# A change to a kernel

A Trainium2 kernel in raw Bass. Each change is traced through the code before it is run; then its result is given, and at the end why.

## The inputs

From the reference program:

~~~python
D_MODEL = 1024
BATCH = 1
SEQ = 256
DEPTH = 2
D_FF = 2816
EPS = 1e-6
FOURIER_GROUPS = 8
FOURIER_GROUP_DIM = 128
FOURIER_WIDTH = FOURIER_GROUPS * FOURIER_GROUP_DIM
DIL_PAIRS = ((128, 1), (512, 4), (2048, 16))
DIL_HEADS_PER_GROUP = 2
DIL_HEAD_DIM = 64
DIL_HEADS = DIL_HEADS_PER_GROUP * len(DIL_PAIRS)
DIL_WIDTH = DIL_HEADS * DIL_HEAD_DIM
DIL_OUT_WIDTH = DIL_HEADS_PER_GROUP * DIL_HEAD_DIM
DIFF_HEADS = 4
DIFF_HEAD_DIM = 64
DIFF_QK_WIDTH = DIFF_HEADS * 2 * DIFF_HEAD_DIM
DIFF_V_DIM = 2 * DIFF_HEAD_DIM
DIFF_V_WIDTH = DIFF_HEADS * DIFF_V_DIM
SUBLN_EPS = 1e-5
Q_BLOCK = 128
IN_WIDTH = FOURIER_WIDTH + 3 * DIL_WIDTH + 2 * DIFF_QK_WIDTH + DIFF_V_WIDTH
N_BRANCHES = 3
NUM_BUCKETS = 32
MAX_DISTANCE = 1024
N_BIAS_HEADS = DIL_HEADS + DIFF_HEADS
NEG_INF = -1e30
DEPTH_2 = 1
MOBA_HEADS = 8
MOBA_HEAD_DIM = 128
MOBA_WIDTH = MOBA_HEADS * MOBA_HEAD_DIM
MOBA_BLOCK = 256
MOBA_TOPK = 3
MOBA_QCHUNK = 32
ROPE_DIM = MOBA_HEAD_DIM // 4
ROPE_THETA = 500000.0
def setup_inputs(seed=0):
    out = dict(first_inputs(seed))
    for name, value in second_inputs(seed + 1).items():
        if name != "x":
            out[name + "_2"] = value
    return out
def setup_inputs(seed=0):
    import zlib
    import numpy as np
    out = dict(_drawn_inputs(seed))
    spreads = {}
    factors = {}
    for name, (base, spread) in spreads.items():
        noise = np.random.default_rng([zlib.crc32(name.encode()), seed]).standard_normal(out[name].shape)
        drawn = base * np.exp(spread * noise) if base else spread * noise
        out[name] = jnp.asarray(drawn.astype(out[name].dtype))
    for name, factor in factors.items():
        out[name] = (out[name] * factor).astype(out[name].dtype)
    return out
~~~

## The kernel

This version passes the check below. Parts that the changes do not touch are left out, as marked.

~~~python
import math
from contextlib import ExitStack
import concourse.bass as bass
from concourse import mybir
import numpy as np
F32 = mybir.dt.float32
U32 = mybir.dt.uint32
I32 = mybir.dt.int32
F32R = mybir.dt.float32r
ALU = mybir.AluOpType
ACT = mybir.ActivationFunctionType
AX = mybir.AxisListType
P = 128
TOK = 256
TT = TOK // P
D = 1024
DC = D // P
LAYERS = 2
D_FF = 2816
FF_TILES = D_FF // P
UNIT = DC * P
TILE_UNITS = 3
TILE = TILE_UNITS * UNIT
RING = 4
# ... lines 25 to 42 left out
OUTS = DC // 2
# ... lines 44 to 51 left out
MOE_RING = DC
EXPERT_TILES = EXPERTS * DC + 4
EXTRA = 4
PLACES = MOE_RING + EXTRA
# ... lines 56 to 59 left out
CAP = 64
PASSES = TOK // CAP
# ... lines 62 to 69 left out
STARTS = (0, 69, 138)
# ... lines 71 to 87 left out
EXTRA1 = K2_ROUTER
AFTER_EXTRA1 = EXTRA1 + TILE
AT_X, AT_KONST1, AT_SMALL, AT_MOD, AT_MODGAIN, AT_COLS, AT_KONST, AT_CPAD, AT_LP, AT_LPALL = (
    0, 2048, 3328, 3392, 3440, 3456, 3568, 3960, 4216, 4272)
AT_BIAS, AT_RING, AT_UNITS, AT_HS, AT_REST = 4384, 9504, 21792, 29984, 34080
SBUF_BASE, SBUF_FLOATS = 16512, 53208
def build(nc, stream, experts, x_in, konst_in, ada_in, c_in, layer_in, lam_in, cols_in, relb_in, onehot_in, konst1_in,
          konst2_in, norm_in, bias_rows, out):
    with ExitStack() as ctx:
        def sb(name, at, shape, dt=F32):
            assert at + math.prod(shape[1:]) <= SBUF_FLOATS, name
            return nc.alloc_sbuf_tensor_at(name, shape, dt, offset=SBUF_BASE + 4 * at)
        def rest(name, at, *shape, dt=F32):
            return sb(name, AT_REST + at, [P, *shape], dt)
        def sem(name):
            return ctx.enter_context(nc.semaphore(name))
        x = sb("x", AT_X, [P, DC, TOK])
        small = sb("small", AT_SMALL, [P, 64])
        mod = sb("mod", AT_MOD, [P, ADA])
        modgain = sb("modgain", AT_MODGAIN, [P, 2 * DC])
        cols = sb("cols", AT_COLS, [P, COLS])
        konst = sb("konst", AT_KONST, [P, KONST])
        both_gain = sb("both_gain", AT_LP, [P, DC])
        both_weight = sb("both_weight", AT_LP + DC, [P, DC])
        both_square = sb("both_square", AT_LP + 2 * DC, [P, DC])
        lp_all = sb("lp_all", AT_LPALL, [P, LAYERS, LP])
        konst1 = sb("konst1", AT_KONST1, [P, KONST1])
        bias = sb("bias", AT_BIAS, [P, BIAS_HEADS, TT, TOK])
        konst2 = sb("konst2", AT_BIAS, [P, KONST2])
        ring = sb("ring", AT_RING, [P, RING, TILE])
        u_hi = [sb(f"u_hi{i}", AT_UNITS + 2 * i * UNIT, [P, UNIT], F32R) for i in range(BUFS)]
        u_lo = [sb(f"u_lo{i}", AT_UNITS + (2 * i + 1) * UNIT, [P, UNIT], F32R) for i in range(BUFS)]
        hs = sb("hs", AT_HS, [P, DC, 2, TOK], F32R)
        h = rest("h", 0, DC, TOK)
        sq = rest("sq", 0, DC, TOK)
        std = rest("std", 2048, 4 * TOK)
        rstd = rest("rstd", 3072, 4 * TOK)
        sqsum = rest("sqsum", 3840, TOK)
        h_raw = rest("h_raw", 4096, DC, TOK)
        sq_plain = rest("sq_plain", 6144, DC, TOK)
        lamv = rest("lamv", 3328, LAYERS, 4 * DH)
        lamt = rest("lamt", 2304, 4 * DH)
        lam_terms = rest("lam_terms", 2560, 2, DH)
        vecs = rest("vecs", 8192, 4, VEC)
        relb = rest("relb", 10240, BIAS_HEADS)
        onehot = rest("onehot", 14592, 4, VEC)
        x_tok = rest("x_tok", 0, TT, D)
        gu = rest("gu", 4096, 4, 2, TOK)
        acts = rest("acts", 6144, 4, 2, TOK, dt=F32R)
        qk = rest("qk", 4096, QK_CHUNKS, TOK)
        vc = rest("vc", 7680, TT, 512)
        vb = rest("vb", 8704, TT, 384)
        a_tok = rest("a_tok", 9472, TT, D)
        S = [rest(f"S{i}", 11520 + 768 * i, 768) for i in range(3)]
        C_MAX, C_SUM, C_REC = (8, 10, 28), (12, 14, 30), (24, 26, 59)
        PT = rest("PT", 13824, 2, 768)
        oc = rest("oc", 15360, DIFF_HEADS, TOK)
        ocs = rest("ocs", 16384, DIFF_HEADS, 2, TOK, dt=F32R)
        obs = rest("obs", 1024, 2, TOK, dt=F32R)
        ada_w = [rest(f"ada_w{i}", 8192 + i * TILE, ADA_COLS, D) for i in range(3)]
        c_rows = rest("c_rows", 8192 + 3 * TILE, D)
        fours = rest("fours", 4096, FOURIER_GROUPS, 2, TOK, dt=F32R)
        dft1 = rest("dft1", 8192, 2, TOK)
        fraw = rest("fraw", 11520, 2, 2, TOK)
        fsin = rest("fsin", 12544, 2, 2, P)
        sg = rest("sg", 8192, 2, 3, TOK)
        mraw = rest("mraw", 9728, 2, TOK)
        ms = rest("ms", 10240, DC, 2, TOK, dt=F32R)
        mqk = rest("mqk", 4096, 16, TOK)
        mv = rest("mv", 8192, TT, D)
        mS = [rest(f"mS{i}", 10240 + 384 * i, 384) for i in range(3)]
        mPT = rest("mPT", 11392, 2, 384)
        gqk = rest("gqk", 12288, 2 * GLA_HEADS, TOK)
        oas = rest("oas", 14528, HEADS, 2, TOK, dt=F32R)
        off = sb("off", AT_KONST1, [P, GLA_HEADS, P])
        glow = sb("glow", AT_KONST1 + 1024, [P, TOK])
        lg = rest("lg", 4096, GLA_HEADS, TOK)
        acc = rest("acc", 4096, TT, GLA_HEADS, P)
        bcum = rest("bcum", 5120, GLA_HEADS * TOK)
        gtmp = rest("gtmp", 6144, GLA_HEADS * TOK)
        expd = rest("expd", 7168, GLA_HEADS * TOK)
        gv = rest("gv", 8192, TT, D)
        gr = rest("gr", 10240, DC, TOK)
        qkd = [rest(f"qkd{i}", 2048 * i, 2 * GLA_HEADS, TOK) for i in range(2)]
        go = rest("go", 12288, DC, TOK)
# ... lines 173 to 180 stand in the diff
        lgt = rest("lgt", 4544, TT, EXPERTS)
        sels = rest("sels", 4608, TT, TOPK, EXPERTS)
        fullest = rest("fullest", 4864, 1)
        flagf = rest("flagf", 4872, PASSES - 1)
        sq_six = rest("sq_six", 14528, TOK)
# ... lines 186 to 193 stand in the diff
        gate_rows = rest("gate_rows", 12832, D)
        gate_half = rest("gate_half", 13856, D // 2)
        exl = rest("exl", 15040, TT, EXPERTS)
        wt = rest("wt", 15104, TT, 4, EXPERTS)
        total = rest("total", 15360, EXPERTS)
        top8 = rest("top8", 15392, TT, 8)
        topi = rest("topi", 15408, TT, 8, dt=U32)
        topf = rest("topf", 15424, TT, TOPK)
        topsum = rest("topsum", 15432, TT)
        neg_max = rest("neg_max", 15440, TT)
        route_w = sb("route_w", AT_CPAD, [P, DC, EXPERTS])
        shift_w = sb("shift_w", AT_BIAS + AFTER_EXTRA1, [P, EXPERTS])
        fold = sb("fold", AT_BIAS + AFTER_EXTRA1 + 40, [P, EXPERTS])
        flags = sb("flags", AT_BIAS + AFTER_EXTRA1 + 32, [P, PASSES], I32)
# ... lines 208 to 225 stand in the diff
        ystd = small[:, 44:46]
        yrec = small[:, 46:48]
        rtok = small[:, 16:18]
        osum = small[:, 48:56]
        ps = ctx.enter_context(nc.psum_tensor("ps", [P, 8, 512], F32))
        ident = konst[:, K_ID:K_ID + P]
        ones = konst[:, K_ONES:K_ONES + P]
        ones_tok = konst[:, K_ONES:K_ONES + TOK]
        eps_col = {EPS1: konst[:, K_EPS:K_EPS + 1], EPS2: konst[:, K_EPS + 1:K_EPS + 2]}
        one_col = konst[:, K_EPS + 2:K_EPS + 3]
        eps_both = konst[:, K_EPS + 3:K_EPS + 4]
        dseq = konst1[:, K1_DSEQ:K1_DSEQ + 2 * TOK].rearrange("p (a b) -> p a b", b=TOK)
        dch = konst1[:, K1_DCH:K1_DCH + 2 * P].rearrange("p (a b) -> p a b", b=P)
        count_up = konst2[:, K2_IOTA:K2_IOTA + 2 * CAP]
        before = konst2[:, K2_BEFORE:K2_BEFORE + P]
        router = konst2[:, K2_ROUTER:K2_ROUTER + DC * EXPERTS].rearrange("p (a b) -> p a b", b=EXPERTS)
        brouter = konst2[:, K2_BROUTER:K2_BROUTER + EXPERTS]
        bout = konst2[:, K2_BOUT:K2_BOUT + D]
        causal = konst2[:, K2_CAUSAL:K2_CAUSAL + 384]
        cosT = konst2[:, K2_COS:K2_COS + TOK]
        sinT = konst2[:, K2_SIN:K2_SIN + TOK]
        rotT = konst2[:, K2_ROT:K2_ROT + ROT]
        glaw = konst2[0:RANK, K2_GLAW:K2_GLAW + 512]
        RAW_LEVEL = len(LEVELS)
        def level_count(v):
            return 3 + v * TT
        def level_banks(v):
            return 0 if v == RAW_LEVEL + 1 else 4 if v == len(LEVELS) else 2 * ((v + 1) % 2)
        def level_mask(i):
            return konst2[:, K2_LEVEL + i * P:K2_LEVEL + (i + 1) * P]
        SSUM, DOWN = 2, 4
        FIRST_VALUES, SECOND_VALUES = (4, 5, 6, 7), (2, 3, 5, 7)
        VEC_BANKS = (2, 3, 4, 5)
        FSUM = 7
        SECOND_OUT = (0, 1, 6, 7)
        BIAS_BANKS = (5, 3, 4, 7)
        LAST_BANKS = ((6, 7), (2, 5))
        tile_landed = [sem(f"tile_landed{i}") for i in range(RING)]
        unit_started, unit_hi, unit_lo = sem("unit_started"), sem("unit_hi"), sem("unit_lo")
        ada_landed = [sem(f"ada_landed{i}") for i in range(3)]
        ada_made = sem("ada_made")
        moe_landed = [sem(f"moe_landed{i}") for i in range(RING, PLACES)]
        moe_used = sem("moe_used")
        konst_landed, tokens_moved, par_landed = sem("konst_landed"), sem("tokens_moved"), sem("par_landed")
        rel_landed, konst1_landed, konst2_landed = sem("rel_landed"), sem("konst1_landed"), sem("konst2_landed")
        c_landed, c_ready = sem("c_landed"), sem("c_ready")
        lam_landed = sem("lam_landed")
        xt_ready = sem("xt_ready")
        vec_ready, vec_taken = sem("vec_ready"), sem("vec_taken")
        rows_written, bias_landed = sem("rows_written"), sem("bias_landed")
        x_ready = sem("x_ready")
        sq_ready, ssum_ready, std_ready = sem("sq_ready"), sem("ssum_ready"), sem("std_ready")
        sqsum_ready = sem("sqsum_ready")
        h_hi, h_ready, rstd_ready = sem("h_hi"), sem("h_ready"), sem("rstd_ready")
        h2_made, h2_hi, h2_ready = sem("h2_made"), sem("h2_hi"), sem("h2_ready")
        rtok_ready, rtok_taken = sem("rtok_ready"), sem("rtok_taken")
        qk_ready = sem("qk_ready")
        qk_taken, gates_scaled = sem("qk_taken"), sem("gates_scaled")
        gate_ready, gate_moved, up_ready, up_moved = sem("gate_ready"), sem("gate_moved"), sem("up_ready"), sem("up_moved")
        gu_scaled, silu_ready, act_ready = sem("gu_scaled"), sem("silu_ready"), sem("act_ready")
        act_made = sem("act_made")
        down_done = sem("down_done")
        proj_ready, proj_taken = sem("proj_ready"), sem("proj_taken")
        logits_ready, scores_made, max_ready = sem("logits_ready"), sem("scores_made"), sem("max_ready")
        exp_ready, probs_ready = sem("exp_ready"), sem("probs_ready")
        pt_ready, pt_taken = sem("pt_ready"), sem("pt_taken")
        ob_ready, ob_hi, ob_taken = sem("ob_ready"), sem("ob_hi"), sem("ob_taken")
        oc_ready, oc_taken = sem("oc_ready"), sem("oc_taken")
        oa_ready, oa_hi, oa_taken = sem("oa_ready"), sem("oa_hi"), sem("oa_taken")
        osq_ready, ossum_ready, ostd_ready = sem("osq_ready"), sem("ossum_ready"), sem("ostd_ready")
        oc_made, oc_turned, oc_hi, yc_ready = sem("oc_made"), sem("oc_turned"), sem("oc_hi"), sem("yc_ready")
        lamdot_ready, lamexp_ready = sem("lamdot_ready"), sem("lamexp_ready")
        dft1_ready, dft1_taken = sem("dft1_ready"), sem("dft1_taken")
        dft2_ready, sines_taken, four_made = sem("dft2_ready"), sem("sines_taken"), sem("four_made")
        four_hi, four_ready = sem("four_hi"), sem("four_ready")
        gates_ready, sig_ready, ys_ready = sem("gates_ready"), sem("sig_ready"), sem("ys_ready")
        merged_made, merged_hi, merged_ready = sem("merged_made"), sem("merged_hi"), sem("merged_ready")
        out_ready = sem("out_ready")
        rot_ready, roped = sem("rot_ready"), sem("roped")
        z_ready, zb_ready, sp_ready = sem("z_ready"), sem("zb_ready"), sem("sp_ready")
# ... lines 306 to 308 left out
        go_made, go_hi, gla_ready = sem("go_made"), sem("go_hi"), sem("gla_ready")
        base_ready, base_taken, route_ready, route_taken = sem("base_ready"), sem("base_taken"), sem("route_ready"), sem("route_taken")
        squares_ready = sem("squares_ready")
        topexp_ready, picks_made = sem("topexp_ready"), sem("picks_made")
        htok_ready, htok_taken = sem("htok_ready"), sem("htok_taken")
        ranks_ready, flags_ready = sem("ranks_ready"), sem("flags_ready")
        bias_sums_ready, ybias_taken = sem("bias_sums_ready"), sem("ybias_taken")
        place_ready, xg_ready, xg_taken = sem("place_ready"), sem("xg_ready"), sem("xg_taken")
        placeT_ready, placeT_taken = sem("placeT_ready"), sem("placeT_taken")
        hid_ready, htok_copied, turned = sem("hid_ready"), sem("htok_copied"), sem("turned")
        glu_ready, esig_ready, eact_ready = sem("glu_ready"), sem("esig_ready"), sem("eact_ready")
        eout_taken = sem("eout_taken")
        scat_ready, scat_added = sem("scat_ready"), sem("scat_added")
        diag_ready, rows_ready, rows_taken, bout_scaled = sem("diag_ready"), sem("rows_ready"), sem("rows_taken"), sem("bout_scaled")
        xtok_copied, y_made, passes_ended = sem("xtok_copied"), sem("y_made"), sem("passes_ended")
        row_landed, y_weighed, half_squared = sem("row_landed"), sem("y_weighed"), sem("half_squared")
        out_made, y_scaled = sem("out_made"), sem("y_scaled")
        dve_step = sem("dve_step")
        class Steps:
            def __init__(self, eng, sem):
                self.eng, self.sem, self.base, self.k = eng, sem, 0, 0
            def __call__(self, ins):
                ins.then_inc(self.sem, 1)
                self.k += 1
                self.eng.wait_ge(self.sem, self.base + self.k)
        def unit_count(l, k, g=0):
            return l * LU + g * 12 + (k + 1)
        def buffer_of(l, k):
            return k % BUFS if l == LAYERS else layer_buffer(k)
        def place_of(l, k):
            return STARTS[l] + k // TILE_UNITS, k % TILE_UNITS
        def f_count(l, f, i, g=0):
            return l * (2 * FF_TILES) + g * 4 + (f * FF_TILES + i + 1)
        def landed_count(t, g=0):
            return (g + (t // RING + 1)) * 16
        def raw_unit(l, k):
            t, pos = place_of(l, k)
            return ring[:, t % RING, pos * UNIT:(pos + 1) * UNIT]
        IN_PART, OUT_PART = slice(0, 2 * DC * P), slice(2 * DC * P, TILE)
        LAST_STARTED = LAYERS * LU + SU + 4
        STREAMED = (STARTS[LAYERS] + ST) // RING
        def place_landed(place):
            return tile_landed[place] if place < RING else moe_landed[place - RING]
        def in_rows(r, i):
            return slots[(r * DC + i) % PLACES][:, IN_PART]
        def out_rows(p, g, r, i):
            if isinstance(p, int) and isinstance(g, int) and (p, g, r * DC + i + 4) == (0, 0, PLACES):
                return early_columns[:, :]
            return slots[(r * DC + i + 4) % PLACES][:, OUT_PART]
        def wait_tile(eng, p, g, r, i):
            place, n = (r * DC + i) % PLACES, (r * DC + i) // PLACES + 1
            if place < RING:
                n += STREAMED
            if isinstance(p, int) and isinstance(g, int) and (p, g, r * DC + i) == (0, 0, PLACES):
                eng.wait_ge(row_landed, 16)
            eng.wait_ge(place_landed(place), (p * (SLOT_USES if place < MOE_RING else EXTRA_USES) + g * (TURNS * DC // PLACES) + n) * 16)
        block = ctx.enter_context(nc.Block())
        @block.sync
        def _(sp):
            sp.dma_start(konst[:, :], konst_in).then_inc(konst_landed, 16)
            sp.dma_start(x_tok[:, :, :], x_in.rearrange("(t p) d -> p t d", p=P)).then_inc(tokens_moved, 16)
            sp.dma_start(lp_all[:, :, :], layer_in).then_inc(par_landed, 16)
            sp.dma_start(ring[:, 0, 0:UNIT], stream[0][:, 0:UNIT]).then_inc(par_landed, 16)
            sp.dma_start(relb[0:BUCKETS + 1], relb_in).then_inc(rel_landed, 16)
            sp.dma_start(onehot[0:BUCKETS + 1], onehot_in).then_inc(rel_landed, 16)
            sp.dma_start(cols[:, :], cols_in).then_inc(rel_landed, 16)
            sp.dma_start(ring[:, 0, UNIT:TILE], stream[0][:, UNIT:TILE]).then_inc(tile_landed[0], 16)
            for s in range(1, RING):
                sp.dma_start(ring[:, s, :], stream[s]).then_inc(tile_landed[s], 16)
            sp.dma_start(lamv[:, :, :], lam_in).then_inc(lam_landed, 16)
            def wait_free(l, t):
                sp.wait_ge(unit_lo, unit_count(l, min((t + 1) * TILE_UNITS, SU if l == LAYERS else LU) - 1))
            for t in range(RING, STARTS[LAYERS] + RING):
                l = 1 if t - RING >= STARTS[1] else 0
                wait_free(l, t - RING - STARTS[l])
                sp.dma_start(ring[:, t % RING, :], stream[t]).then_inc(tile_landed[t % RING], 16)
            def load(place, t, part=slice(0, TILE)):
                sp.dma_start(slots[place][:, part], experts[t][:, part]).then_inc(place_landed(place), 16)
            for t in range(RING, ST):
                wait_free(LAYERS, t - RING)
                place = (STARTS[LAYERS] + t) % RING
                sp.dma_start(ring[:, place, :], stream[STARTS[LAYERS] + t]).then_inc(tile_landed[place], 16)
# ... lines 391 to 396 stand in the diff
            first_expert_tile(0)
            sp.wait_ge(gates_ready, LAYERS * DC + DC)
            first_expert_tile(4)
            sp.wait_ge(ys_ready, LAYERS * DC + DC)
            load(MOE_RING, MOE_RING)
            sp.wait_ge(merged_ready, LAYERS * DC + DC)
            load(MOE_RING + 2, MOE_RING + 2)
            for j in range(1, RING):
                wait_free(LAYERS, ST - RING + j)
                first_expert_tile(j)
            sp.wait_ge(out_ready, LAYERS * OUTS + 3)
            first_expert_tile(6)
            sp.wait_ge(unit_started, LAST_STARTED)
# ... lines 410 to 417 stand in the diff
                    sp.wait_ge(moe_used, p * (EXPERTS * DC) + t + (1 - PLACES - 4))
                    load(place, t)
                for t in range(PLACES, PLACES + 4):
                    sp.wait_ge(hid_ready, p * (EXPERTS * DC) + (t - PLACES) + 1)
                    load(t % PLACES, t, IN_PART if isinstance(p, int) and t == PLACES else slice(0, TILE))
                for t in range(PLACES + 4, 2 * PLACES):
                    load_after_out(t, t % PLACES)
                with sp.Fori(1, EXPERTS * DC // (2 * PLACES)) as h:
                    for j in range(2 * PLACES):
                        load_after_out(h * (2 * PLACES) + j, j % PLACES)
                for t in range(EXPERTS * DC // (2 * PLACES) * (2 * PLACES), EXPERTS * DC):
                    load_after_out(t, t % PLACES)
                for t in range(EXPERTS * DC, LAST_TILE):
                    sp.wait_ge(moe_used, p * (EXPERTS * DC) + t + (1 - PLACES - 4))
                    load(t % PLACES, t, OUT_PART)
            expert_pass(0)
            sp.wait_ge(moe_used, PLACES - 3)
            sp.dma_start(norm_rows[:, :], norm_in.to_broadcast([P, D])).then_inc(row_landed, 16)
            sp.wait_ge(flags_ready, 1)
            again = sp.value_load(flags[0:1, 1:2], min_val=0, max_val=1)
            with sp.If(again > 0):
                with sp.Fori(1, PASSES) as p:
                    needed = sp.value_load(flags[0:1, bass.ds(p, 1)], min_val=0, max_val=1)
                    with sp.If(needed > 0):
                        for j in range(PLACES):
                            sp.wait_ge(moe_used, p * (EXPERTS * DC) + (j + 1 - MOE_RING if j < MOE_RING else 0))
                            first_expert_tile(j)
                        expert_pass(p)
            for t, made in enumerate((y_scaled, out_made)):
                sp.wait_ge(made, 1)
                sp.dma_start(out[t * P:(t + 1) * P, :], y_tok[:, t, :]).then_inc(tokens_moved, 16)
            sp.wait_ge(tokens_moved, (1 + TT) * 16)
        @block.gpsimd
        def _(pool):
            pool.wait_ge(tile_landed[0], 16)
            pool.dma_start(konst1[:, :], konst1_in).then_inc(konst1_landed, 16)
            pool.dma_start(c_rows[:, :], c_in.to_broadcast([P, D])).then_inc(c_landed, 16)
            for g in range(4):
                heads = slice(2 * g, 2 * g + 2) if g < DIL_GROUPS else slice(2 * g, BIAS_HEADS)
                pool.wait_ge(vec_taken, g + 1)
                n = heads.stop - heads.start
                pool.dma_start(bias_rows[heads], vecs[heads, g, :].unsqueeze(1).to_broadcast([n, P, VEC])).then_inc(rows_written, 16)
            pool.wait_ge(rows_written, 4 * 16)
            for qt in range(TT):
                skew = bass.AP(bias_rows.tensor, (TOK - 1) - qt * P,
                               [[VEC - 1, P], [P * VEC, BIAS_HEADS], [1, TOK]])
                pool.dma_start(bias[:, :, qt, :], skew).then_inc(bias_landed, 16)
            def condition_tiles(w):
                if w % 2:
                    pool.wait_ge(out_ready, (w // 2 + 1) * OUTS)
                if w > 0:
                    pool.wait_ge(ada_made, w * WINDOW_TILES * ADA_COLS)
                if w % 2:
                    pool.dma_start(c_rows[:, :], c_in.to_broadcast([P, D])).then_inc(c_landed, 16)
                for i in range(WINDOW_TILES):
                    if i >= len(ada_w):
                        pool.wait_ge(ada_made, (w * WINDOW_TILES + i - len(ada_w) + 1) * ADA_COLS)
                    b = i % len(ada_w)
                    pool.dma_start(ada_w[b][:, :, :], ada_in[w * WINDOW_TILES + i].rearrange("p (a b) -> p a b", b=D)).then_inc(ada_landed[b], 16)
            for w in range(3):
                condition_tiles(w)
            pool.wait_ge(scores_made, LAYERS * UNITS)
            pool.dma_start(konst2[:, :], konst2_in).then_inc(konst2_landed, 16)
            condition_tiles(3)
            pool.wait_ge(out_ready, LAYERS * OUTS + 1)
            def diagonals(col):
                pool.tensor_tensor(diag[:, :, :], ident.unsqueeze(1).to_broadcast([P, DC, P]), col.unsqueeze(2).to_broadcast([P, DC, P]),
                                   ALU.mult).then_inc(diag_ready, 1)
            diagonals(mod[:, 5 * DC:6 * DC])
            pool.wait_ge(rows_taken, 3)
            pool.wait_ge(xg_taken, 2)
            pool.tensor_tensor(bout, bout, gate_rows[:, :], ALU.mult).then_inc(bout_scaled, 1)
            pool.wait_ge(row_landed, 2 * 16)
            pool.wait_ge(passes_ended, 1)
            pool.wait_ge(scat_added, EXPERTS * (2 * TT) - 2)
            pool.tensor_tensor(y_normed[:, :], y_tok[:, 0, :], norm_rows[:, :], ALU.mult).then_inc(y_weighed, 1)
        @block.scalar
        def _(a):
            def round_unit(l, k, g=0):
                t, pos = place_of(l, k)
# ... lines 498 to 519 left out
            def root(q, eps, bank=SSUM):
                a.wait_ge(ssum_ready, q + 1)
                nc.scalar.activation(std[:, 0:TOK], ps[:, bank, 0:TOK], ACT.Sqrt, bias=eps_col[eps],
                                     scale=1.0 / D).then_inc(std_ready, 1)
# ... lines 524 to 727 left out
            nc.scalar.activation(std[:, 0:TOK], ps[:, SSUM, 0:TOK], ACT.Sqrt, bias=eps_both, scale=1.0 / D).then_inc(std_ready, 1)
# ... lines 729 to 746 left out
            nc.scalar.activation(std[:, TOK:2 * TOK], ps[:, SSUM, 0:TOK], ACT.Sqrt, bias=eps_col[EPS1], scale=1.0 / D).then_inc(std_ready, 1)
# ... lines 748 to 817 left out
            def round_merged2(m):
                a.wait_ge(merged_made, L * DC + m + 1)
                nc.scalar.activation(ms2[:, m, 0, :], mraw2[:, m % 2, :], ACT.Copy).then_inc(merged_hi, 1)
            def sigmoids(m):
                a.wait_ge(gates_ready, L * DC + m + 1)
                for j in range(2):
                    c = C_BMERGE + j * DC + m
                    e = nc.scalar.activation(sg2[:, m % 2, j, :], ps[:, 2 + 2 * (m % 2), j * TOK:(j + 1) * TOK], ACT.Sigmoid,
# ... lines 826 to 855 left out
            squares(Q + 2, sq2, OUTS - 1)
            a.wait_ge(x_ready, (Q + 2) * OUTS + OUTS)
            nc.scalar.activation(sq2[:, 6, :], x[:, 6, :], ACT.Square).then_inc(sq_ready, 1)
            a.wait_ge(route_ready, 1)
            nc.scalar.activation(rlog[:, :], ps[:, 0, 0:TOK], ACT.Copy).then_inc(route_taken, 1)
            a.wait_ge(ssum_ready, Q + 3)
            nc.scalar.activation(std_tok, ps[:, 6:6 + TT, 0], ACT.Sqrt, bias=eps_col[EPS2], scale=1.0 / D).then_inc(std_ready, 1)
            def take_htok(i):
                half, t = divmod(i, TT)
                a.wait_ge(htok_ready, i + 1)
# ... lines 866 to 873 left out
            for i, bank in enumerate((0, 7)):
                part = slice(i * CAP, (i + 1) * CAP)
                a.wait_ge(rows_ready, i + 1)
# ... lines 877 to 882 left out
            def take_places(n, b):
                a.wait_ge(placeT_ready, n + 1)
                nc.scalar.activation(placeT[:, b, :], ps[:, 5, 0:TOK], ACT.Copy).then_inc(placeT_taken, 1)
            def take_hidden(n, j):
                a.wait_ge(hid_ready, n * DC + (2 * j + 2))
                nc.scalar.activation(hid_tok[:, j % 2, :], ps[:, j % 2, 0:2 * P], ACT.Copy).then_inc(htok_copied, 1)
            def expert_step(n, j, b, last=False):
                a.wait_ge(glu_ready, n * PAIRS + (j + 1))
                nc.scalar.activation(sig[:, j % 2, :, :], glu[:, j % 2, :, :], ACT.Sigmoid, scale=ALPHA).then_inc(esig_ready, 1)
# ... lines 892 to 932 left out
            nc.scalar.activation(ystd[:, 0:1], ysum[:, 0:1], ACT.Sqrt, bias=eps_col[EPS2], scale=1.0 / D).then_inc(std_ready, 1)
# ... lines 934 to 937 left out
            nc.scalar.activation(ystd[:, 1:2], ysum[:, 1:2], ACT.Sqrt, bias=ysum[:, 2:3], scale=1.0 / D).then_inc(std_ready, 1)
# ... lines 939 to 942 left out
        def _(v):
# ... lines 944 to 1338 left out
            def add_level(i, place=None):
                raw = i == RAW_LEVEL + 1
                for t in range(TT):
                    made = (0 if raw else level_count(i - 1)) + t
                    n = made if place is None else level_count(place - 1) + t
# ... lines 1344 to 1406 left out
            def low_go(i):
                cs = slice(2 * i, 2 * i + 2)
                v.wait_ge(go_hi, i + 1)
                nc.vector.tensor_tensor(gos[:, cs, 1, :], go[:, cs, :], gos[:, cs, 0, :].bitcast(F32), ALU.subtract).then_inc(gla_ready, 1)
# ... lines 1411 to 1424 left out
            def combine(m):
# ... lines 1426 to 1428 left out
                step(nc.vector.tensor_tensor(sg2[:, m % 2, :, :], sg2[:, m % 2, :, :], ps[:, b0 + 1, :].rearrange("p (a b) -> p a b", b=TOK), ALU.mult))
                nc.vector.tensor_tensor(mraw2[:, m % 2, :], sg2[:, m % 2, 0, :], sg2[:, m % 2, 1, :], ALU.add).then_inc(merged_made, 1)
            def low_merged2(m):
                v.wait_ge(merged_hi, L * DC + m + 1)
                nc.vector.tensor_tensor(ms2[:, m, 1, :], mraw2[:, m % 2, :], ms2[:, m, 0, :].bitcast(F32), ALU.subtract).then_inc(merged_ready, 1)
# ... lines 1434 to 1454 left out
            for b in range(OUTS):
# ... lines 1456 to 1458 left out
                if b == 2:
                    v.wait_ge(sq_ready, (Q + 2) * OUTS + 3 + 2)
                    step(nc.vector.tensor_tensor(sq2[:, 0:2, :], sq2[:, 0:2, :], sq2[:, 2:4, :], ALU.add))
                    step(nc.vector.tensor_tensor(sq2[:, 0:2, :], sq2[:, 0:2, :], sq2[:, 4:6, :], ALU.add))
                    nc.vector.tensor_tensor(sq_six[:, :], sq2[:, 0, :], sq2[:, 1, :], ALU.add).then_inc(squares_ready, 1)
            def copy_xtok(i):
                half, t = divmod(i, TT)
                v.wait_ge(htok_ready, i + 1)
                nc.vector.tensor_copy(y_tok[:, t, half * 512:half * 512 + 512], ps[:, 2 + i, :]).then_inc(xtok_copied, 1)
            v.wait_ge(x_ready, (Q + 2) * OUTS + OUTS)
            step(nc.vector.tensor_tensor(sq2[:, 7, :], x[:, 7, :], x[:, 7, :], ALU.mult))
            v.wait_ge(sq_ready, (Q + 2) * OUTS + OUTS + 2)
            nc.vector.tensor_tensor(sq_two[:, :], sq2[:, 6, :], sq2[:, 7, :], ALU.add).then_inc(squares_ready, 1)
# ... lines 1472 to 1496 left out
            def find_places(e):
                for t in range(TT):
                    op = nc.vector.tensor_scalar(place[:, t, :], count_up, rank[:, t, e:e + 1] if isinstance(e, int) else rank[:, t, bass.ds(e, 1)], None, ALU.is_equal)
# ... lines 1500 to 1508 left out
            def take_tokens(p, e, b, after_first=True):
# ... lines 1510 to 1513 left out
                for half in range(2 if halves else 1):
# ... lines 1515 to 1517 left out
                    moe(nc.vector.tensor_tensor(xg[:, b, cs, :], ps[:, 2 + half, cs.start * CAP:cs.stop * CAP].rearrange("p (a b) -> p a b", b=CAP),
                                                modgain[:, DC + cs.start:DC + cs.stop].unsqueeze(2).to_broadcast([P, count, CAP]), ALU.mult))
                    nc.vector.tensor_tensor(xg[:, b, cs, :], xg[:, b, cs, :],
                                            mod[:, 3 * DC + cs.start:3 * DC + cs.stop].unsqueeze(2).to_broadcast([P, count, CAP]),
                                            ALU.add).then_inc(xg_taken, 1)
            def expert_step(p, e, j, b, after=True, places=True, last=False):
# ... lines 1524 to 1526 left out
                for h in range(2):
                    c = 2 * j + h
                    nc.vector.tensor_scalar(lin[:, j % 2, h, :], ps[:, 3, h * P + CAP:h * P + 2 * CAP], konst2[:, bass.ds(e * 16 + (K2_BEXP + DC + c), 1)],
                                            LIMIT, ALU.add, ALU.min)
                    op = nc.vector.tensor_scalar(glu[:, j % 2, h, :], ps[:, 3, h * P:h * P + CAP], konst2[:, bass.ds(e * 16 + (K2_BEXP + c), 1)],
# ... lines 1532 to 1534 left out
                moe(nc.vector.tensor_scalar(lin[:, j % 2, :, :], lin[:, j % 2, :, :], -LIMIT, 1.0, ALU.max, ALU.add))
                moe(nc.vector.tensor_tensor(lin[:, j % 2, :, :], lin[:, j % 2, :, :], glu[:, j % 2, :, :], ALU.mult))
                v.wait_ge(esig_ready, n * PAIRS + (j + 1))
                nc.vector.tensor_tensor(eact[:, j % 2, :, :], lin[:, j % 2, :, :], sig[:, j % 2, :, :], ALU.mult).then_inc(eact_ready, 1)
# ... lines 1539 to 1565 left out
            def begin_pass(p):
                n = p * EXPERTS
                take_tokens(p, 0, 0, after_first=False)
                if isinstance(p, int):
# ... lines 1570 to 1572 left out
                    step(nc.vector.tensor_scalar(flagf[:, :], count_up[:, 0:PASSES - 1], float(CAP), fullest[:, 0:1], ALU.mult, ALU.is_lt))
# ... lines 1574 to 1597 left out
            with v.If(again > 0):
                with v.Fori(1, PASSES) as p:
                    needed = v.value_load(flags[0:1, bass.ds(p, 1)], min_val=0, max_val=1)
                    with v.If(needed > 0):
                        moe.base, moe.k = before_experts + p * (EXPERTS * MOE_STEPS + 1) - 1, 0
                        v.wait_ge(placeT_ready, p * EXPERTS)
                        moe(nc.vector.tensor_scalar(rank[:, :, :], rank[:, :, :], -float(CAP), None, ALU.add))
# ... lines 1605 to 1609 left out
            nc.vector.tensor_tensor_reduce(squared_half[:, 1, :], y_tok[:, 1, 512:D], y_tok[:, 1, 512:D], 1.0 / D, EPS2, ALU.mult, ALU.add,
# ... lines 1611 to 1617 left out
            nc.vector.scalar_tensor_tensor(out=y_tok[:, 1, :], in0=y_tok[:, 1, :], scalar=yrec[:, 1:2], in1=norm_rows[:, :], op0=ALU.mult,
                                           op1=ALU.mult).then_inc(out_made, 1)
        @block.tensor
        def _(pe):
# ... lines 1622 to 2054 left out
            def gla_branch(m, k):
                hi, lo = unit(L, k)
                for c in range(DC):
                    if m == 0:
                        pe.wait_ge(gla_ready, c // 2 + 1)
# ... lines 2060 to 2095 left out
            def turn_x(i):
# ... lines 2097 to 2099 left out
                mm.then_inc(htok_ready, 1)
# ... lines 2101 to 2107 left out
            for t in range(TT):
                mm_(ps[:, 6 + t, 0:1], sq_six[:, t * P:(t + 1) * P], ones[:, 0:1], start=True, stop=False)
# ... lines 2110 to 2114 left out
            for t in range(TT):
                mm = mm_(ps[:, 1, t * EXPERTS:(t + 1) * EXPERTS], rlog[:, t * P:(t + 1) * P], fold[:, :], start=True, stop=True)
# ... lines 2117 to 2119 left out
            def rows(half, bank):
                mm_(ps[:, bank, :], ones, diag[:, half * 4:half * 4 + 4, :], start=True, stop=True).then_inc(rows_ready, 1)
# ... lines 2122 to 2141 left out
            def gather(n, first=False, halves=False):
                pe.wait_ge(place_ready, n + 1)
                for c in range(DC):
                    bank = 3 if halves and c >= PAIRS else 2
                    for t in range(TT):
                        mm = mm_(ps[:, bank, c * CAP:(c + 1) * CAP], h_tok[:, t, c * P:(c + 1) * P], place[:, t, 0:CAP], start=t == 0, stop=t == TT - 1)
# ... lines 2148 to 2154 left out
                for t in range(TT):
                    mm = nc.tensor.transpose(ps[:, 5, t * P:(t + 1) * P], place[:, t, :], ident)
                mm.then_inc(placeT_ready, 1)
            def expert_in(p, g, r, j):
# ... lines 2159 to 2161 left out
                for k in range(2):
# ... lines 2163 to 2166 left out
                    for c in range(PAIRS):
                        for h in range(2):
                            at = (2 * c + h) * 2 * P
                            mm = mm_(ps[h * CAP:(h + 1) * CAP, j % 2, 0:2 * P], xg[:, r % 2, k * PAIRS + c, :], w[:, at:at + 2 * P],
                                     start=k == 0 and c == 0, stop=k == 1 and c == PAIRS - 1)
                    mm.then_inc(hid_ready, 1)
            def turn(n, j, first=False):
# ... lines 2174 to 2176 left out
                for h in range(2):
                    mm = nc.tensor.transpose(ps[:, 3, h * P:(h + 1) * P], hid_tok[:, j % 2, h * P:(h + 1) * P], ident)
                mm.then_inc(turned, 1)
            def expert_out(p, g, r, j, first=False, last=False):
# ... lines 2181 to 2184 left out
                for k in range(2):
# ... lines 2186 to 2188 left out
                    for h in range(2):
                        mm = mm_(ps[h * CAP:(h + 1) * CAP, 4, :], eact[:, j % 2, k, :], w[:, h * 512:h * 512 + 512],
                                 start=j == 0 and k == 0, stop=j == PAIRS - 1 and k == 1)
                    mm.then_inc(moe_used, 1)
            def back(n, t, b, banks=(6, 7)):
# ... lines 2194 to 2198 left out
                for h in range(2):
                    rows = slice(h * CAP, (h + 1) * CAP)
                    mm_(ps[:, banks[h], :], placeT[rows, b, t * P:(t + 1) * P], outd[rows, :], start=True, stop=True).then_inc(scat_ready, 1)
# ... lines 2202 to 2281 left out
def later_constants(i):
# ... lines 2283 to 2290 left out
    k[:, K2_IOTA:K2_IOTA + 2 * CAP] = np.tile(np.arange(CAP) + 1, 2)
# ... lines 2292 to 2306 left out
    k[:, K2_BOUT:K2_BOUT + D] = np.tile(i["b_exp_out_2"][0], (4, 1))
# ... lines 2308 to 2346 left out
def tiles_of(units):
    n = -(-len(units) // TILE_UNITS) * TILE_UNITS - len(units)
    units = np.concatenate([units, np.zeros((n, P, UNIT), np.float32)])
    return units.reshape(-1, TILE_UNITS, P, UNIT).transpose(0, 2, 1, 3).reshape(-1, P, TILE)
# ... lines 2351 to 2353 left out
def stagger(t):
    n = 2 * DC * P
    s = np.zeros((EXPERT_TILES, P, TILE), np.float32)
# ... lines 2357 to 2359 left out
def lay_out(i):
    ada = i["w_ada_2"][0].T.reshape(ADA_TILES, ADA_COLS, P, D).transpose(0, 2, 1, 3).reshape(ADA_TILES, P, TILE)
    parts = []
    for l in range(LAYERS):
        w_in = i["w_in"][l]
        qa, ka, va = (w_in[:, D + 384 * n:D + 384 * (n + 1)] for n in range(3))
# ... lines 2366 to 2368 left out
        units = np.concatenate([
# ... lines 2370 to 2372 left out
            by_input(w_in[:, P:D]),
# ... lines 2374 to 2379 left out
    cut = np.cumsum([0, D, D, D, 512, 512, D, D, RANK, D, D])
# ... lines 2381 to 2411 left out
    return {
        "stream": np.concatenate(parts),
        "experts": stagger(experts.reshape(EXPERTS * DC, P, TILE)),
        "x": i["x"].reshape(TOK, D),
        "konst": konst,
        "ada": ada,
        "c": i["c_2"].reshape(1, D),
# ... lines 2419 to 2425 left out
        "norm": i["final_norm_w_2"].reshape(1, D),
    }
def kernel(**inputs):
# ... lines 2429 to 2434 left out
    out = nc.dram_tensor("out", (TOK, D), F32, kind="ExternalOutput").ap()
    build(nc, *args, rows, out)
    r = run_bass_kernel_spmd(nc, [{"in_" + n: a for n, a in arrays.items()}], core_ids=[0])
    return r.results[0]["out"].reshape(1, TOK, D)
~~~

## The check

Each version is built for the chip and then run in the instruction-level simulator with its race detector on. The run must end, and the outputs must be finite and agree with the reference within bounds. A version can fail by a data race, a semaphore race, a deadlock, NaN or inf, wrong values, a read of memory that it has not written, or a refusal by the build. The simulator fills memory that was never written with NaN and refuses most reads of bytes that still belong to an earlier tile.

## Change 1, to the kernel above

~~~diff
--- before.py
+++ after.py
@@ -173,8 +173,8 @@
         gos = rest("gos", 4096, DC, 2, TOK, dt=F32R)
         ms2 = rest("ms2", 0, DC, 2, TOK, dt=F32R)
         sq2 = rest("sq2", 12288, DC, TOK)
-        mraw2 = rest("mraw2", 8192, 2, TOK)
-        sg2 = rest("sg2", 8704, 2, 2, TOK)
+        mraw2 = sb("mraw2", AT_KONST1 + 512, [P, 2, TOK])
+        sg2 = rest("sg2", 11264, 2, 2, TOK)
         wtT = rest("wtT", 4160, TOK)
         sel = rest("sel", 4416, TT, EXPERTS)
         rank = rest("rank", 4480, TT, EXPERTS)
@@ -186,8 +186,8 @@
         rlog = rest("rlog", 14784, TOK)
         sq_two = rest("sq_two", 4096, TOK)
         diag = rest("diag", 11264, DC, P)
-        norm_rows = rest("norm_rows", 8480, D)
-        early_columns = rest("early_columns", 8480, D)
+        norm_rows = rest("norm_rows", 11264, D)
+        early_columns = rest("early_columns", 11264, D)
         squared = rest("squared", 5408, D)
         squared_half = rest("squared_half", 5408 + D, 2, 512)
         y_normed = rest("y_normed", 5408 + 2 * D, D)
@@ -208,18 +208,18 @@
         outd = rest("outd", 4896, D // 2)
         h_tok = rest("h_tok", 0, TT, D)
         y_tok = rest("y_tok", 2048, TT, D)
-        glu = rest("glu", 9504, 2, 2, CAP)
-        lin = rest("lin", 9504 + 4 * CAP, 2, 2, CAP)
-        sig = rest("sig", 9504 + 8 * CAP, 2, 2, CAP)
-        eact = rest("eact", 9504 + 12 * CAP, 2, 2, CAP)
-        place = rest("place", 9504 + 16 * CAP, TT, 2 * CAP)
-        placeT = rest("placeT", 9504 + 20 * CAP, 2, TOK)
-        hid_tok = rest("hid_tok", 9504 + 28 * CAP, 2, 2 * P)
-        xg = rest("xg", 9504 + 36 * CAP, 2, DC, CAP)
+        glu = sb("glu", AT_X, [P, 2, 2, CAP])
+        lin = sb("lin", AT_X + 4 * CAP, [P, 2, 2, CAP])
+        sig = sb("sig", AT_X + 8 * CAP, [P, 2, 2, CAP])
+        eact = sb("eact", AT_X + 12 * CAP, [P, 2, 2, CAP])
+        place = sb("place", AT_X + 16 * CAP, [P, TT, 2 * CAP])
+        placeT = sb("placeT", AT_X + 20 * CAP, [P, 2, TOK])
+        hid_tok = sb("hid_tok", AT_X + 28 * CAP, [P, 2, 2 * P])
+        xg = sb("xg", AT_X + 36 * CAP, [P, 2, DC, CAP])
         slots = [sb(f"slot{j}", AT_RING + j * TILE, [P, TILE]) for j in range(RING)]
         slots += [sb("slot4", AT_UNITS + 3 * TILE, [P, TILE])]
         slots += [sb(f"slot{5 + j}", AT_UNITS + j * TILE, [P, TILE]) for j in range(3)]
-        slots += [rest("slot8", 15456, TILE), sb("slot9", AT_BIAS + EXTRA1, [P, TILE]), rest("slot10", 5408, TILE), sb("slot11", AT_X, [P, TILE])]
+        slots += [rest("slot8", 15456, TILE), sb("slot9", AT_BIAS + EXTRA1, [P, TILE]), rest("slot10", 5408, TILE), rest("slot11", 8192, TILE)]
         std_tok = small[:, 32:34]
         rtok2 = small[:, 34:36]
         ysum = small[:, 40:43]
@@ -391,6 +391,8 @@
                 if t == ST - 4:
                     sp.wait_ge(gates_ready, LAYERS * DC + 2)
                     load(MOE_RING + 1, MOE_RING + 1)
+                    sp.wait_ge(gla_ready, OUTS)
+                    load(MOE_RING + 3, MOE_RING + 3)
             def first_expert_tile(j):
                 load(j, j, IN_PART if j < 4 else slice(0, TILE))
             wait_free(LAYERS, ST - RING)
@@ -410,8 +412,7 @@
             first_expert_tile(7)
             sp.wait_ge(out_ready, LAYERS * OUTS + OUTS)
             first_expert_tile(5)
-            sp.wait_ge(htok_ready, 2 * TT)
-            load(MOE_RING + 3, MOE_RING + 3)
+            sp.wait_ge(rows_ready, 2)
             sp.dma_start(early_columns[:, :], experts[PLACES][:, OUT_PART]).then_inc(row_landed, 16)
             def expert_pass(p):
                 def load_after_out(t, place):
~~~

### Trace

1. The diff in order.
 - `mraw2` leaves rest 8192 for `AT_KONST1 + 512`. `sg2` leaves rest 8704 for rest 11264.
 - `norm_rows` and `early_columns` leave rest 8480 for rest 11264.
 - `glu`, `lin`, `sig`, `eact`, `place`, `placeT`, `hid_tok` and `xg` leave rest 9504 onward for `AT_X` onward.
 - `slot11` leaves `AT_X` for rest 8192.
 - In the sync queue, the load of place 11 (`MOE_RING + 3`) moves from after `htok_ready` 4 to the trip `t == ST - 4`, behind `gla_ready` at `OUTS` = 4.
 - The `early_columns` load now waits for `rows_ready` 2 instead of `htok_ready` 4.

2. Where do the merge buffers stand? `mraw2` holds 2*256 = 512 floats, at konst1 offset 512 to 1024. `off` holds 4*128 = 512 floats there, 0 to 512 (GLA_HEADS is 4, since `glow` begins at 1024 and GLA_HEADS*TOK fills 1024 between `bcum` and `gtmp`). `glow` takes 1024 to 1280. So `mraw2` fills the gap exactly. It also covers part of `konst1`, whose `dseq` and `dch` serve the Fourier branch of the layers before; the last reader is in left-out lines, but `off` already replaces other constants of the same buffer.

3. `sg2` holds 2*2*256 = 1024 floats, rest 11264 to 12288. `go` begins at 12288, so they touch without overlap. `gr` covers 10240 to 12288, and its upper half lies under `sg2`. The first writer is the sigmoid on ScalarE, behind `gates_ready`. Whether the last read of `gr` precedes that depends on left-out lines; nothing printed contradicts it.

4. Expert scratch, by size with CAP = 64: `glu` 0 to 256, `lin` 256 to 512, `sig` 512 to 768, `eact` 768 to 1024, `place` 1024 to 1280, `placeT` 1280 to 1792, `hid_tok` 1792 to 2304, `xg` 2304 to 3328. `x` ends at 2048 and `AT_SMALL` is 3328. The scratch ends exactly at `small`. It crosses the `konst1` area, at 2048 to 3328, and so the `mraw2` bytes at 2560 to 3072, whose last reader is `low_merged2`.

5. Can `place` be written while TensorE still reads `x`? `turn_x` reads `x` and ends with `mm.then_inc(htok_ready, 1)`. VectorE's `copy_xtok(i)` has `v.wait_ge(htok_ready, i + 1)`. The call order against `find_places` is left out, so this stays open, without a printed sign of trouble.

6. Now the tile places. `PLACES` = 12, and the list gives slot8 at rest 15456, slot9 in the bias area, slot10 at `rest("slot10", 5408, TILE)` and slot11 at `rest("slot11", 8192, TILE)`. TILE = 3*8*128 = 3072. Slot10 spans 5408 to 8480. Slot11 spans 8192 to 11264. Do they intersect? 8480 - 8192 = 288 floats, so the last 288 columns of slot10 and the first 288 columns of slot11 are the same 1152 bytes on every partition. The old `norm_rows` at 8480 stood exactly at slot10's end, which confirms that end. Before the change slot11 was at `AT_X` and the intersection did not exist.

7. Does use in time keep them apart? The sync queue issues `load(MOE_RING + 3, MOE_RING + 3)` in the stream loop, with `part` the full `slice(0, TILE)`. It writes 8192 to 11264 and increments `moe_landed` of place 11. Later the queue does `sp.wait_ge(merged_ready, LAYERS * DC + DC)` and `load(MOE_RING + 2, MOE_RING + 2)`, which writes 5408 to 8480, again whole, and increments place 10's semaphore. Both write 8192 to 8480. Between them the sync queue waits on `unit_lo`, `gates_ready`, `ys_ready` and `merged_ready`. None of these is incremented by the place 11 DMA; the merge works on ring tiles. The consumer of place 11 is `wait_tile`, whose only printed use is for expert tiles, after both loads.

8. Does the shared queue order them? The Trainium skill's page "DMA: Bandwidth & Descriptors" states that two DMAs through one engine or queue are not ordered in completion; only the completion semaphore gives that. No wait on place 11's semaphore stands before the place 10 load. So two DMAs write the same SBUF bytes, and no wait on place 11's own semaphore stands between them.

9. What follows if the order happens to be as issued? Slot10's columns 2784 to 3071, in `OUT_PART`, replace slot11's columns 0 to 287, in `IN_PART` (0 to 2048). `expert_in` for tile 11 reads `w[:, at:at + 2 * P]` from at = 0, so it takes `w_out` numbers as input weights. Wrong hidden values result. In the other order tile 10's first round uses `early_columns` only for tile 12's out part; the out part of slot10 is read for index 6 and is then damaged. One of the two tiles is always wrong.

10. Do the reloads meet too? Place 10's next tile is 22, loaded after a wait on `moe_used` alone, writing the same bytes of which tile 11's first columns are part; place 11's own reload of tile 23 then writes them again. The pair recurs for every round of 12 tiles, each write unordered with the other's landing except through readers.

11. The rest of the late hunks. `early_columns` at 11264 to 12288 shares bytes with `diag`. `diag` is read by `rows(half, bank)`, each matmul incrementing `rows_ready`, and TensorE ends matmuls in program order, so `rows_ready` 2 closes the first two reads of `diag`. A third `rows_taken` exists (`pool.wait_ge(rows_taken, 3)`), but the second `rows` half covers chunks 4 to 7; whether a later call reads `diag` again is left out. `slot11` ends at 11264, where `diag`, `sg2` and `norm_rows` start, so no overlap there.

12. Does the early place 11 load strike `gv` (8192 to 10240) or `gr`? The wait is `gla_ready` 4, incremented by `low_go`, which comes after `go` is made. `gv` feeds the GLA sums before `go`. That order closes through `go_hi`. `mraw2`'s old home at 8192 has been vacated, so that motive of the move is met.

13. Weighing. The build admits overlapping fixed allocations, as the layout uses them everywhere. The certain fault is the 288-float overlap of slot10 and slot11: two DMA writes to the same bytes, met during the second block's merge, long before any output is compared. Wrong values would be behind it. The forecast is a data race.

Verdict before the run: it fails with a data race (chance of passing: 3 in 100).

### Result

The version read memory that it had not written, or went out of bounds.

~~~text
RuntimeError: Attempt to read data for sbuf tensor slot11_187 (id: 144) accessed memory that's potentially conflicting with
  - slot10_186 (line 99, 
~~~

## Trying a fix

Steps 6 to 8 found it: slot11_187 at rest 8192 meets slot10_186, which ends at 8480; the message is cut after line 99. Slot10 must end at 8192, so `outd` needs another home: rest 12288 to 12800, vacated by the old `xg`, is free.

~~~diff
--- before.py
+++ after.py
@@ -206,5 +206,5 @@
         fold = sb("fold", AT_BIAS + AFTER_EXTRA1 + 40, [P, EXPERTS])
         flags = sb("flags", AT_BIAS + AFTER_EXTRA1 + 32, [P, PASSES], I32)
-        outd = rest("outd", 4896, D // 2)
+        outd = rest("outd", 12288, D // 2)
         h_tok = rest("h_tok", 0, TT, D)
         y_tok = rest("y_tok", 2048, TT, D)
@@ -220,5 +220,5 @@
         slots += [sb("slot4", AT_UNITS + 3 * TILE, [P, TILE])]
         slots += [sb(f"slot{5 + j}", AT_UNITS + j * TILE, [P, TILE]) for j in range(3)]
-        slots += [rest("slot8", 15456, TILE), sb("slot9", AT_BIAS + EXTRA1, [P, TILE]), rest("slot10", 5408, TILE), rest("slot11", 8192, TILE)]
+        slots += [rest("slot8", 15456, TILE), sb("slot9", AT_BIAS + EXTRA1, [P, TILE]), rest("slot10", 5120, TILE), rest("slot11", 8192, TILE)]
         std_tok = small[:, 32:34]
         rtok2 = small[:, 34:36]
~~~

Slot10 takes 5120 to 8192 and only touches slot11. It clears `flagf`, which ends at 4875. `outd` sits between `norm_rows` and `gate_rows`, over `sq2` rows that VectorE has already summed. `y_normed` still reaches 8480, now over slot11, but its Pool write waits for nearly all expert additions. Left-out readers of `diag`, `gr` or konst1 could still expose a second race; a pass is likely. Chance of passing: 83 in 100.

The patched version passed the check.

The pass confirms that the patched layout builds, runs race-free and gives right values; the patched version was not run on a chip. It cures the fault and keeps every move of the change; in the line that places slot11 it alters only the start of slot10. The 288 floats that `y_normed` shares with slot11 come from change 1, and the patch leaves them as they are. Cause and forecast guess in part: "is free" and "already summed" need `outd`'s left-out writer to follow `go` and `sq2`. Moving slot11 up, with the buffers above it, might also separate the two slots.

## Why change 1 failed

The deciding rule comes from the check's text: most reads of bytes that still belong to an earlier tile are refused. Slot10 is loaded later, so the first refused read is likely `expert_in` taking tile 11's first columns. Before the change slot11 stood at `AT_X`, far from slot10. By the code, a chip would be harmed too (not run): one tile's weights overwrite another's.

The trace in hindsight. Steps 6 to 9 reached the cause with correct numbers; the failure kind was wrong. Step 13 says "The forecast is a data race", taking step 8's pair of writes as what the checker meets first. It never asked which rule fires at the first read. Step 9 followed the issued order to that read, then drew only wrong values from it.

The run reported no race between step 8's two DMA writes.

Step 10 holds by the printed waits: tile 22's load into place 10 waits for `moe_used` of 22 - 15 = 7 and tile 23's load into place 11 for 8, and neither wait covers the landing of the other's new tile. The patched version separates the two slots and passed, so no second fault in the check stood behind the overlap.

To carry over. When a buffer moves among fixed allocations, add its full length to its start and compare the range with every buffer live at the same time. If two overlap, follow the later write to the first read under the other name, since this checker may refuse that read without reporting the write pair.
